# A change to a kernel

A Trainium2 kernel in raw Bass. Each change is traced through the code before it is run; then its result is given, and at the end why.

## The inputs

From the reference program:

~~~python
D_MODEL = 1024
BATCH = 1
SEQ = 512
DEPTH = 2
CHUNK = 64
N_META = 16
N_MIXERS = 2
D_FF = 4 * D_MODEL
EPS = 1e-6
M_HEADS = 8
M_DQK = D_MODEL // (2 * M_HEADS)
M_DV = D_MODEL // M_HEADS
M_QK = M_HEADS * M_DQK
M_V = M_HEADS * M_DV
M_IN = 2 * M_QK + 2 * M_V + 2 * M_HEADS
M_CHUNK = 64
A_HEADS = 8
A_DH = D_MODEL // (2 * A_HEADS)
A_DV = 2 * A_DH
Q_BLOCK = 128
SUBLN_EPS = 1e-5
N_MLSTM = (DEPTH + 1) // 2
N_DIFF = DEPTH // 2
kernel_name = "hybrid_mlstm_diffattn_stream_encoder"
_drawn_inputs = setup_inputs
def setup_inputs(seed: int = 0) -> dict:
    key = jax.random.key(seed)
    ks = jax.random.split(key, 16)
    nrm = jax.random.normal
    f32 = jnp.float32
    x = nrm(ks[0], (BATCH, SEQ, D_MODEL), f32)
    meta_tokens = nrm(ks[1], (N_META, D_MODEL), f32)
    norm_gains = 1.0 + 0.02 * nrm(ks[2], (DEPTH, 2, D_MODEL), f32)
    mlstm_w_in = nrm(ks[3], (N_MLSTM, D_MODEL, M_IN), f32) * D_MODEL ** -0.5
    ig_bias = 0.1 * nrm(ks[4], (N_MLSTM, M_HEADS), f32)
    fg_bias = jnp.linspace(3.0, 6.0, M_HEADS, dtype=f32)[None, :] + 0.1 * nrm(ks[5], (N_MLSTM, M_HEADS), f32)
    mlstm_b_gate = jnp.concatenate([ig_bias, fg_bias], axis=-1)
    mlstm_head_gain = 1.0 + 0.02 * nrm(ks[6], (N_MLSTM, M_V), f32)
    mlstm_w_out = nrm(ks[7], (N_MLSTM, M_V, D_MODEL), f32) * M_V ** -0.5
    diff_w_in = nrm(ks[8], (N_DIFF, D_MODEL, 3 * D_MODEL), f32) * D_MODEL ** -0.5
    diff_lambda = 0.1 * nrm(ks[9], (N_DIFF, 4, A_DH), f32)
    diff_head_gain = 1.0 + 0.02 * nrm(ks[10], (N_DIFF, A_HEADS * A_DV), f32)
    diff_w_out = nrm(ks[11], (N_DIFF, A_HEADS * A_DV, D_MODEL), f32) * (A_HEADS * A_DV) ** -0.5
    mlp_w_up = nrm(ks[12], (DEPTH, D_MODEL, D_FF), f32) * D_MODEL ** -0.5
    mlp_w_down = nrm(ks[13], (DEPTH, D_FF, D_MODEL), f32) * D_FF ** -0.5
    final_gain = 1.0 + 0.02 * nrm(ks[14], (D_MODEL,), f32)
    return {"x": x, "meta_tokens": meta_tokens, "norm_gains": norm_gains,
            "mlstm_w_in": mlstm_w_in, "mlstm_b_gate": mlstm_b_gate,
            "mlstm_head_gain": mlstm_head_gain, "mlstm_w_out": mlstm_w_out,
            "diff_w_in": diff_w_in, "diff_lambda": diff_lambda,
            "diff_head_gain": diff_head_gain, "diff_w_out": diff_w_out,
            "mlp_w_up": mlp_w_up, "mlp_w_down": mlp_w_down, "final_gain": final_gain}
def setup_inputs(seed=0):
    import zlib
    import numpy as np
    out = dict(_drawn_inputs(seed))
    spreads = {}
    factors = {'mlstm_head_gain': 5.08, 'diff_lambda': 8.0, 'diff_head_gain': 7.245, 'final_gain': 2.853}
    for name, (base, spread) in spreads.items():
        noise = np.random.default_rng([zlib.crc32(name.encode()), seed]).standard_normal(out[name].shape)
        drawn = base * np.exp(spread * noise) if base else spread * noise
        out[name] = __import__('jax').numpy.asarray(drawn.astype(out[name].dtype))
    for name, factor in factors.items():
        out[name] = (out[name] * factor).astype(out[name].dtype)
    return out
~~~

## The kernel

This version passes the check below. Parts that the changes do not touch are left out, as marked.

~~~python
from contextlib import ExitStack
import math
import concourse.bass as bass
from concourse import mybir
ALU = mybir.AluOpType
ACT = mybir.ActivationFunctionType
AX = mybir.AxisListType
F32 = mybir.dt.float32
F32R = mybir.dt.float32r
BF16 = mybir.dt.bfloat16
ds = bass.ds
P = 128
D = 1024
NMETA = 16
X = 512
T = NMETA + X
HALF = T // 2
CB = D // P
FF = 4096
GROUPS = FF // D
# ... lines 21 to 31 left out
RAW = 2
# ... lines 33 to 38 left out
PAIRS = 8 * GROUPS
def is_up(i):
    return 0 <= i < PAIRS and i % 8 < 4
def crossed(i):
    return is_up(i) and i >= PLAIN
PRODUCTS = ("A11", "A12", "S2", "S3", "S1", "S4", "A22")
def pe_order():
    for i in range(PAIRS):
        yield from [(i, e) for e in (PRODUCTS if crossed(i) else (0, 1))]
def counted(things):
    return {x: n + 1 for n, x in enumerate(things)}
DONE = counted(pe_order())
# ... lines 51 to 61 stand in the diff
FORM = {"S1": 0, "S2": 1, "S3": 2, "A22": 3}
UP_BANKS = [(0, 2, 4, 0), (4, 5, 4, 5)]
def bank_of(i, name):
    return (7 * (i % 8) + PRODUCTS.index(name)) % 8
def summed(i, sum_):
    return 7 * (RANK[i] - 1) + SUMS[sum_]
# ... lines 68 to 76 left out
DCOL = [sum(q[2] - q[1] for q in PIECES[:n]) for n in range(len(PIECES) + 1)]
DW = DCOL[-1]
D_FULL = DCOL[-2]
# ... lines 80 to 82 left out
B_SC, B_TR1, B_PV1 = (2, 4), 6, 7
# ... lines 84 to 112 left out
def exists(h):
    return not isinstance(h, int) or 0 <= h < HEADS
def program(nc, a, out):
    with ExitStack() as ctx:
# ... lines 117 to 140 left out
        raw = new("raw", [P, RAW, CB, 2 * P])
        tbuf = new("tbuf", [P, T])
        abuf_at = cursor[0]
        abuf = new("abuf", [P, T])
# ... lines 145 to 147 left out
        ones_r = new("ones_r", [P, P], F32R)
        ones = ones_r[:, :].bitcast(F32)
        head_mean = new("head_mean", [P, P], F32R)
# ... lines 151 to 167 left out
        sqh, sql = (place(n, [P, T], F32R, w0, limit) for n in ("sqh", "sql"))
        dmat = place("dmat", [P, DW], F32, w0, limit)
        phi, plo = (place(n, [P, DW], F32R, w0, limit) for n in ("phi", "plo"))
        dsum_at = w0[0]
        dsum = place("dsum", [P, T], F32, w0, limit)
        dsl = place("dsl", [P, T], F32R, [dsum_at], limit)
        dsh = place("dsh", [P, T], F32R, w0, limit)
        ks, qhs, qls, vh, vl, of, mbc, nmbc = (
            [place(f"{name}{par}", shape, dt, w0, limit) for par in range(2)]
            for name, shape, dt in (("ks", [P, T], F32R), ("qhs", [P, T], F32R), ("qls", [P, T], F32R),
                                    ("vh", [P, 5, P], F32R), ("vl", [P, 5, P], F32R), ("of", [P, T], F32), ("mbc", [P, T], F32),
                                    ("nmbc", [P, T], F32)))
# ... lines 180 to 187 left out
        hi, lo, lof = [], [], []
# ... lines 189 to 196 left out
        t1 = place("t1", [P, HALF], F32, w0, limit)
# ... lines 198 to 233 left out
        sqh1 = place("sqh1", [P, X], F32R, w0, limit)
        sql1 = place("sql1", [P, X], F32R, [abuf_at + 4 * NMETA], limit)
        hg = place("hg", [P, CB, X], F32, [y_at], y_end)
        fin = place("fin", [P, 4, D], F32, [arena], limit)
        ps = ctx.enter_context(nc.psum_tensor("ps", [P, 8, 512], F32))
        gate_rows = nc.dram_tensor("gate_rows", [2 * HEADS, T], F32).ap()
        def sem(name):
            return ctx.enter_context(nc.semaphore(name))
        def sems(names):
            return [sem(n) for n in names.split()]
        first_pe, first_act, first_dve = sems("first_pe first_act first_dve")
        raw_in = [sem(f"raw_in{i}") for i in range(RAW)]
        mrow_in = [sem(f"mrow_in{i}") for i in range(2)]
        nrow_in = [sem(f"nrow_in{i}") for i in range(2)]
        small_in, gains_in, more_in, meta_come, lamv_in, m_sent, nm_sent, out_sent = sems("small_in gains_in more_in meta_come lamv_in m_sent nm_sent out_sent")
        ones_made, consts, ident_made, gw_zero = sems(
            "ones_made consts ident_made gw_zero ")
        x_t, hx_rd = sems("x_t hx_rd ")
        split_hi, split_lo, unit_done, evac = sems("split_hi split_lo unit_done evac")
        h_ready, yh_done, y_ready, sq_done, acc_done, sum_done, ln_done, rb_ready = sems(
            "h_ready yh_done y_ready sq_done acc_done sum_done ln_done rb_ready")
        sqa_done, ah_done, a_ready = sems("sqa_done ah_done a_ready")
# ... lines 256 to 264 stand in the diff
        stack_hi, stack_lo, v_t, dexp, dready, emn_done = sems(
            "stack_hi stack_lo v_t dexp dready emn_done")
# ... lines 267 to 272 stand in the diff
        unit_in = [sem(f"unit_in{i}") for i in range(3)]
        half_in = sem("half_in")
        qhi_done, qlo_done, khi_done, klo_done, v_t1, vt_rd1, meta_t, meta_rd = sems(
            "qhi_done qlo_done khi_done klo_done v_t1 vt_rd1 meta_t meta_rd")
        pv_done1, pv_sq1, pv_rd1, ssq_done1, hln_done1, rs_rd1, z_mul1, zh_rd1 = sems(
            "pv_done1 pv_sq1 pv_rd1 ssq_done1 hln_done1 rs_rd1 z_mul1 zh_rd1")
        sc_done = [sem(f"sc_done{c}") for c in range(2)]
        max_done = [sem(f"max_done{c}") for c in range(2)]
        exp_done = [sem(f"exp_done{c}") for c in range(2)]
        rden_rd, e1_rd, attn_rd, at_t, at_rd, atl_rd = sems("rden_rd e1_rd attn_rd at_t at_rd atl_rd")
        mask_base, mask_half, mask_made, qm_done, vtl_rd1, metal_rd, vm_rd1, vm_dup, meta_dup = sems(
            "mask_base mask_half mask_made qm_done vtl_rd1 metal_rd vm_rd1 vm_dup meta_dup")
        lam_dve, lam_act = sems("lam_dve lam_act")
        hg_done, fsum, fln, frs, fmul_act, fmul_dve = sems("hg_done fsum fln frs fmul_act fmul_dve")
        out_t = [sem(f"out_t{i}") for i in range(2)]
        w_in0, w_in1 = a["mlstm_w_in"][0], a["diff_w_in"][0]
        w_out0, w_out1 = a["mlstm_w_out"][0], a["diff_w_out"][0]
        def columns(w, c0, n):
            return w.rearrange("(k p) m -> p k m", p=P)[:, :, ds(c0, n)]
# ... lines 292 to 313 left out
        def last_use(i, item):
            p = i - 2
# ... lines 316 to 323 stand in the diff
                return DONE[p, "A22" if m else "A12"]
            return DONE[p, m]
        block = ctx.enter_context(nc.Block())
        @block.sync
        def _(sp):
# ... lines 329 to 332 left out
            sp.dma_start(graw[:, :, :], columns(w_in0, GATE_COL, 16)).then_inc(small_in, 16)
            bg = a["mlstm_b_gate"].rearrange("l (g o) -> (l g) o", o=1)
            sp.dma_start(bias_i[:, :], bg[0:HEADS, :]).then_inc(small_in, 16)
            sp.dma_start(bias_f[FG_ROW:FG_ROW + HEADS, :], bg[HEADS:2 * HEADS, :]).then_inc(small_in, 16)
            load_x(1)
            def load(slot, src, split=None):
                if split is not None:
                    sp.wait_ge(split_lo, split)
                sp.dma_start(raw[:, slot, :, :], src).then_inc(raw_in[slot], 16)
# ... lines 342 to 347 left out
            def head0(h, split):
                for j in range(3):
# ... lines 350 to 355 left out
                    else:
                        sp.dma_start(raw[:, j // 2, :, P * (j % 2):P * (j % 2) + P],
                                     columns(w_in0, h * P + D * j, P)).then_inc(unit_in[j], 16)
            def out_weights(w, base):
                if base == U_OUT0:
                    sp.wait_ge(split_lo, base - 2)
# ... lines 362 to 368 left out
            def mlp(layer):
                up = a["mlp_w_up"][layer]
                down = a["mlp_w_down"][layer].rearrange("(g k p) m -> g p k m", k=CB, p=P)
                for i in range(PAIRS):
                    g, j = i // 8, i % 4
# ... lines 374 to 382 stand in the diff
            with sp.Fori(1, HEADS) as i:
                head0(i, i * 3 - 2)
# ... lines 385 to 391 stand in the diff
                    load_unit(j, columns(w_in1, i * P + D * j, P), i * 3 + (U_IN1 + j - 2))
# ... lines 393 to 396 left out
            for n in range(8):
                i, q = n // 2, n % 2
                sp.wait_ge(fmul_act, n + 1)
                sp.wait_ge(fmul_dve, n + 1)
                sp.dma_start(quarters(out[0, P * i:P * (i + 1), :])[:, :, q, :], quarters(fin[:, i, :])[:, :, q, :]).then_inc(out_sent, 16)
            sp.wait_ge(out_sent, 8 * 16)
        @block.gpsimd
        def _(pool):
# ... lines 405 to 454 left out
            for hd in range(-2, HEADS):
# ... lines 456 to 479 stand in the diff
            for par in range(2):
# ... lines 481 to 492 left out
            for par in (1, 0):
                if par == 0:
                    pool.wait_ge(m_done, N_DONE)
# ... lines 496 to 499 left out
            pool.wait_ge(mask_made, 10)
# ... lines 501 to 509 stand in the diff
                return nc.scalar.activation(o, i, ACT.Copy, scale=scale)
            def split(u, k, layer):
# ... lines 512 to 515 left out
                copy(wh[:, k, :, :], raw[:, k // 2, :, P * (k % 2):P * (k % 2) + P]).then_inc(split_hi, 1)
            def split_unit(u, j, layer, head):
# ... lines 518 to 521 left out
                copy(wh[:, j, :, :], raw[:, j // 2, :, P * (j % 2):P * (j % 2) + P]).then_inc(split_hi, 1)
            def norm_prep(n, b, spans):
# ... lines 524 to 526 left out
                nc.scalar.activation(abuf[:, t0:T], h[:, b, t0:T], ACT.Square).then_inc(sq_done, 1)
            def norm_factor(n, spans, bank=B_SUM):
                act.wait_ge(sum_done, n + 1)
                src = ps[:, bank:bank + 2, 0:HALF] if len(spans) == 2 else ps[:, bank, 0:X]
# ... lines 531 to 536 left out
            for n, (name, first) in enumerate((("mlstm_head_gain", "l"), ("diff_head_gain", "l"), ("final_gain", ""))):
                src = a[name].rearrange("l (c p) -> (l c) p" if first else "(c p) -> c p", p=P)
# ... lines 539 to 565 left out
            fg = slice(FG_ROW, FG_ROW + HEADS)
            act.wait_ge(gate_dve, 1)
            nc.scalar.activation(gabs[fg, :], gx[fg, :], ACT.Abs, bias=bias_f[fg, 0:1]).then_inc(gate_act, 1)
            act.wait_ge(gate_act, 1)
# ... lines 570 to 576 stand in the diff
                    act.wait_ge(first_pe, STEP["m_spread"])
# ... lines 578 to 583 stand in the diff
                    last = nc.scalar.activation(dmat[0:rows, DCOL[n]:DCOL[n + 1]], m, ACT.Exp,
                                                bias=ucol[0:rows, j, ds(n1, 1)], scale=-1.0)
                last.then_inc(dexp, 1)
            def row(par, pair):
                act.wait_ge(nrow_in[1 - par], pair * 16 + 16 * (par + 1))
                nc.scalar.activation(nmbc[1 - par][:, :], nmbc[1 - par][:, :], ACT.Exp, scale=2.0).then_inc(emn_done, 1)
            def step0(hd, par, pair):
                n1, nxt = hd + 1, exists(hd + 1)
                first = isinstance(hd, int) and hd < 0
                if exists(hd):
                    wait(act, pv_done, hd)
                    for n, (c0, c1) in enumerate(P_CUTS):
                        act.wait_ge(p_done, hd * len(P_CUTS) + (n + 1))
                        if c0 < D_FULL:
                            copy(phi[:, c0:c1], dmat[:, c0:c1]).then_inc(ph_done, 1)
                        else:
                            copy(p16[64:80, :], dmat[0:16, c0:c1])
# ... lines 601 to 607 stand in the diff
                    act.wait_ge(evac, hd * 3 + 3)
                    wait(act, w_done, hd)
                    nc.scalar.activation(tbuf[:, :], of[par][:, :], ACT.Abs).then_inc(lsig, 1)
                    act.wait_ge(lsig, hd * 3 + 1)
# ... lines 612 to 617 stand in the diff
                    copy(ks[1 - par][0:64, :], qkf[64:128, :])
                    copy(qhs[1 - par][0:64, :], qkf[0:64, :])
# ... lines 620 to 627 left out
                if exists(hd):
# ... lines 629 to 631 left out
                    for b, t0, t1 in ((B_ND, 0, QSPLIT), (B_ND + 1, QSPLIT, T)):
# ... lines 633 to 642 stand in the diff
                    nc.scalar.activation(acc[:, QSPLIT:T], ps[:, B_ND + 1, 0:T - QSPLIT], ACT.Square).then_inc(den_sq, 1)
                    if not nxt:
                        act.wait_ge(unit_done, U_OUT0)
                        split(U_OUT0 + 2, 2, 0)
                if nxt and not first:
# ... lines 648 to 696 left out
            def mlp(layer, spans):
# ... lines 698 to 700 left out
                def form_hi(i, group):
                    act.wait_ge(s_made, 4 * (ranks + RANK[i] - 1) + (3 if group == "S23" else 4))
                    act.wait_ge(m_done, items + last_use(i, "S3" if group == "S23" else "S4"))
                    rows = slice(8, 16) if group == "S23" else slice(16, 24)
                    copy(hi[1 - i % 2][:, rows, :], lof[1 - i % 2][:, rows, :]).then_inc(m_hi, 1)
# ... lines 706 to 714 stand in the diff
                    copy(t1[:, 0:w], ps[:, bank_of(i, "A11"), 0:w]).then_inc(t1_done, 1)
                def squares(i, m):
                    k = 2 * (i % 8) + m
                    b = 8 * (4 * layer + i // 8) + k
                    if crossed(i):
                        act.wait_ge(m_relu, 2 * (ranks + RANK[i] - 1) + m + 1)
                    else:
                        act.wait_ge(m_evac, layer * N_PLAIN + PLAINS[i, m])
                    wait(act, a_ready, b - 1)
                    nc.scalar.activation(ab[m][:, t0:T], tb[m][:, t0:T], ACT.Square).then_inc(sqa_done, 1)
                    nc.scalar.activation(ah[:, k, t0:T], tb[m][:, t0:T], ACT.Square).then_inc(ah_done, 1)
# ... lines 726 to 785 left out
            def scores(n, i, c):
# ... lines 787 to 791 left out
                src = ps[:, b, 0:w] if i < 3 else ps[:, b:b + 2, 0:HALF]
# ... lines 793 to 810 left out
            def step1(hd, par, pair):
# ... lines 812 to 838 left out
                        scores(hd * 4 + 1, 1, c)
# ... lines 840 to 851 stand in the diff
                    for c in range(2):
# ... lines 853 to 922 left out
        def _(dve):
# ... lines 924 to 954 left out
            def low(c):
# ... lines 956 to 994 left out
            V.tensor_tensor_scan(gb[:, :], gone[ig, :], glf[ig, :], 0.0, ALU.mult, ALU.add).then_inc(gate_dve, 1)
            dve.wait_ge(gate_dve, 5)
            V.scalar_tensor_tensor(gu[:, :], gi[:, :], bias_i[:, 0:1], gb[:, :], ALU.add, ALU.subtract).then_inc(gate_dve, 1)
            dve.wait_ge(gate_dve, 6)
            V.tensor_tensor_scan(gm[:, :], gu[:, :], gu[:, :], 0.0, ALU.max, ALU.max).then_inc(gate_dve, 1)
            def stacks_lo(n1, par):
# ... lines 1001 to 1003 left out
                V.tensor_tensor(qls[1 - par][0:64, :], q, qhs[1 - par][0:64, :].bitcast(F32),
                                ALU.subtract).then_inc(stack_lo, 1)
# ... lines 1006 to 1008 left out
            V.tensor_tensor(gnm[:, :], gb[:, :], gm[:, :], ALU.add).then_inc(gate_dve, 1)
            dve.wait_ge(gate_dve, 8)
# ... lines 1011 to 1029 stand in the diff
                if exists(hd):
                    dve.wait_ge(s_done, hd + 1)
                    dve.wait_ge(dready, hd + 1)
                    dm = dmat
                    V.scalar_tensor_tensor(dm[0:16, D_FULL:DW], ps[0:16, B_S0 + 3, 272:288], SCORE_SCALE,
                                           dm[0:16, D_FULL:DW], ALU.mult, ALU.mult).then_inc(p_done, 1)
# ... lines 1036 to 1041 left out
                    for n, (c0, c1) in enumerate(P_CUTS):
                        dve.wait_ge(ph_done, hd * len(P_CUTS) + (n + 1))
                        if c0 < D_FULL:
                            last = V.tensor_tensor(plo[:, c0:c1], dm[:, c0:c1], phi[:, c0:c1].bitcast(F32), ALU.subtract)
# ... lines 1046 to 1070 stand in the diff
                    V.tensor_tensor(acc[:, :], acc[:, :], nmbc[par][:, :], ALU.max).then_inc(x_rd, 1)
                if nxt and not first:
                    split(n1 * 3 + 3, 0)
                elif exists(hd) and not nxt:
                    split(U_OUT0 + 2, 2)
                if exists(hd):
# ... lines 1077 to 1080 left out
                    V.scalar_tensor_tensor(acc[:, QSPLIT:T], acc[:, QSPLIT:T], EPS, ps[:, B_ND + 1, 0:T - QSPLIT],
                                           ALU.mult, ALU.add).then_inc(t_rd, 1)
                if nxt and not first:
                    split(n1 * 3 + 4, 1)
                if exists(hd):
                    dve.wait_ge(hln_done, hd + 1)
                    dve.wait_ge(w_done, hd + 1)
                    V.scalar_tensor_tensor(acc[:, :], acc[:, :], -0.5, of[par][:, :], ALU.mult, ALU.add).then_inc(e_done, 1)
# ... lines 1089 to 1141 left out
            def mlp(layer, spans):
# ... lines 1143 to 1145 left out
                def form(i, name, after):
# ... lines 1147 to 1152 left out
                    if name == "S1":
                        dve.wait_ge(m_raw[i % 2], 16 * (PAIRS // 2 * layer + i // 2 + 1))
                    wait(dve, s_made, after and made + after)
                    dve.wait_ge(m_done, items + last_use(i, name))
                    V.tensor_tensor(f[:, out_rows, :], x, y, op).then_inc(s_made, 1)
                def form_lo(i, group):
                    dve.wait_ge(s_made, 4 * (ranks + RANK[i]))
                    dve.wait_ge(m_hi, layer * N_READY + READY[i, group])
# ... lines 1161 to 1166 stand in the diff
                    base = 7 * (ranks + RANK[i] - 1)
                    p = lambda product: ps[:, bank_of(i, product), 0:w]
                    first, second = slice(t0, mid), slice(mid, T)
                    if name == "C11":
                        dve.wait_ge(m_done, items + DONE[i, "A12"])
                        dve.wait_ge(t1_done, ranks + RANK[i])
                        wait(dve, ah_done, block_of(i, 0) - 1)
                        o, x, y = tb[0][:, first], t1[:, 0:w], p("A12")
                    elif name == "U2":
                        dve.wait_ge(m_done, items + DONE[i, "S2"])
                        wait(dve, c_done, base)
                        o, x, y = u2[:, 0:w], t1[:, 0:w], p("S2")
                    elif name == "U3":
                        dve.wait_ge(m_done, items + DONE[i, "S3"])
# ... lines 1181 to 1205 left out
                def evacuate(i, m):
                    dve.wait_ge(m_done, items + DONE[i, m])
                    src = plain_out(layer, i, m)
# ... lines 1209 to 1234 left out
                for i in range(PAIRS):
# ... lines 1236 to 1250 left out
                    if crossed(i):
                        total(i, "C11")
                    if crossed(i + 1):
                        form_lo(i + 1, "S14")
                    if crossed(i):
# ... lines 1256 to 1262 stand in the diff
                    if layer == 0 and i == PAIRS - 1:
                        split(U_IN1, 0)
                    if is_up(i) and not crossed(i):
# ... lines 1266 to 1268 left out
                        evacuate(i, 1)
# ... lines 1270 to 1276 stand in the diff
                    if crossed(i):
                        total(i, "C22")
                        total(i, "U4")
                    if after:
                        form(i + 2, "S1", 0)
# ... lines 1282 to 1357 left out
            def step1(hd, par, pair):
# ... lines 1359 to 1373 left out
                if exists(n1):
                    scaled(n1 * 3 + U_IN1, 0, SEQ, qf1[:, :],
# ... lines 1376 to 1381 stand in the diff
                    dve.wait_ge(qhi_done, n1 + 1)
                    for c in range(2):
                        b0, b1 = 64 * c, 64 - 64 * c
                        last = V.scalar_tensor_tensor(qst[1 - par][c][b1:b1 + 64, :], qf1[b0:b0 + 64, NMETA:T], SCORE_SCALE,
                                                      qst[1 - par][c][b0:b0 + 64, :].bitcast(F32), ALU.mult, ALU.subtract)
# ... lines 1387 to 1457 left out
        def _(pe):
            mm = nc.tensor.matmul
# ... lines 1460 to 1498 left out
            def weighted(par, passes, done):
                seen = set()
# ... lines 1501 to 1511 left out
            def step0(hd, par, pair):
                n1, nxt = hd + 1, exists(hd + 1)
                first = isinstance(hd, int) and hd < 0
                if exists(hd):
# ... lines 1516 to 1520 left out
                    for j, t0, t1, b, c in PIECES:
                        s0, rows = TILES0[j]
# ... lines 1523 to 1538 left out
                if nxt and not first:
                    part0(n1, 1, 0, CB)
                elif not nxt:
                    out_part0(1, 1, 5)
                if exists(hd):
# ... lines 1544 to 1551 stand in the diff
                else:
                    out_part0(1, 5, 7)
                if exists(hd):
# ... lines 1555 to 1562 stand in the diff
                if first:
                    pe.wait_ge(gate_dve, 6)
                    pe.wait_ge(rb_ready, 1)
                    for s, (t0, w) in enumerate(TILES0):
# ... lines 1567 to 1643 left out
            def mlp(layer, spans):
# ... lines 1645 to 1651 stand in the diff
                        plain_waits(i, m)
                    b, half = plain_bank(layer, i, m), 1 - i % 2
                    mh, ml = (yh, yl) if is_up(i) else (ah, al)
                    for kb in range(first, end):
# ... lines 1656 to 1659 left out
                        for n, (x, y) in enumerate(((hi, mh), (hi, ml), (lo, mh))):
                            for s, (c0, cw) in enumerate(spans):
                                last = mm(ps[:, b + s, 0:cw], x[half][:, 20 * m + kb, :], y[:, kb, c0:c0 + cw],
                                          start=(kb == 0 and n == 0), stop=(kb == CB - 1 and n == 2))
# ... lines 1664 to 1670 stand in the diff
                    if c >= 2:
                        pe.wait_ge(m_evac, plains + c - 1)
                    if crossed(i - 1) and m == 0:
                        pe.wait_ge(c_done, 7 * ranks + summed(i - 1, "U3" if layer == 1 and i == PAIRS - 4 else "U2"))
                    if layer == 1 and i in (PAIRS - 4, PAIRS - 3):
                        pe.wait_ge(c_done, 7 * ranks + summed(PAIRS - 5, (("U3", "U4"), ("C12", "C21"))[i - PAIRS + 4][m]))
                def product(i, name):
# ... lines 1678 to 1687 stand in the diff
                    if i == PLAIN and name == "S2":
                        pe.wait_ge(m_evac, plains + 4)
                        pe.wait_ge(tl_done, 4 * layer + 4)
                    if n >= 8 and i - i % 8 + (n - 8) // 7 >= PLAIN:
                        last, product_ = i - i % 8 + (n - 8) // 7, PRODUCTS[(n - 8) % 7]
                        if product_ == "A11":
                            pe.wait_ge(t1_done, ranks + RANK[last])
                        else:
                            pe.wait_ge(c_done, 7 * ranks + summed(last, FREED[product_]))
                    elif 4 <= n < 8:
                        u = 2 * (i - i % 8) - (2 if layer == 0 else 4) + ((n - 4) // 2 if layer == 0 else n - 4)
                        pe.wait_ge(m_evac, plains + PLAINS[u // 2, u % 2])
                    elif n == 0:
                        pe.wait_ge(c_done, 7 * (ranks + RANK[i] - 1))
# ... lines 1702 to 1770 left out
            def turn_meta(n, b=B_TR1):
# ... lines 1772 to 1774 left out
                    pe.wait_ge(exp_done[1], 4 * HEADS)
# ... lines 1776 to 1786 stand in the diff
                    pe.wait_ge(exp_done[0], 4 * HEADS)
                blocks(U_OUT1 + k, k, ah, al, SEQ, k, U_OUT1, kb0, kb1, z_block(1))
            def step1(hd, par, pair):
                n1, nxt = hd + 1, exists(hd + 1)
# ... lines 1791 to 1862 left out
                elif last_head:
                    out_part(1, 3, 5)
                if exists(hd):
                    if nxt:
# ... lines 1867 to 1873 stand in the diff
                    out_part(1, 6, 7)
# ... lines 1875 to 1888 left out
            mlp(1, SEQ)
# ... lines 1890 to 1896 stand in the diff
                    for n, (x, y) in enumerate(((hi, ah), (hi, al), (lo, ah))):
                        last = mm(ps[:, j % 2, 0:XH], x[half][:, 20 * m + kb, :], y[:, kb, c0:c0 + XH],
                                  start=(kb == 0 and n == 0), stop=(kb == CB - 1 and n == 2))
                last.then_inc(m_done, 1)
            def squares_sum(part, squares, first, end):
# ... lines 1902 to 1949 left out
~~~

## The check

Each version is built for the chip and then run in the instruction-level simulator with its race detector on. The run must end, and the outputs must be finite and agree with the reference within bounds. A version can fail by a data race, a semaphore race, a deadlock, NaN or inf, wrong values, a read of memory that it has not written, or a refusal by the build. The simulator fills memory that was never written with NaN and refuses most reads of bytes that still belong to an earlier tile.

## Change 1, to the kernel above

~~~diff
--- before.py
+++ after.py
@@ -51,11 +51,9 @@
 READY = counted((i, e) for i in range(PAIRS) for e in (("A1", "S23", "S14", "A22") if crossed(i) else (0, 1)))
 PLAINS = counted((i, m) for i in range(PAIRS) if not crossed(i) for m in range(2))
 RANK = counted(i for i in range(PAIRS) if crossed(i))
-LOW = counted((i, e) for i in range(PAIRS) for e in (("S23", "S14") if crossed(i) else (0, 1)))
 STEP = (counted(("gain_t", "meta_t0", "gate_mm", "u_t", "m_spread")) | counted(("hm_rd", "ym_hi", "ucol_rd"))
         | counted(("gain_rd", "ym_made", "gwh_done", "gw_ready", "ym_lo")))
-N_DONE, N_READY, N_PLAIN, N_CROSSED, N_LOW = (len(x) for x in (DONE, READY, PLAINS, RANK, LOW))
-NTH = {i: (n // 2 + 1) for n, i in enumerate(RANK)}
+N_DONE, N_READY, N_PLAIN, N_CROSSED = (len(x) for x in (DONE, READY, PLAINS, RANK))
 SUMS = {"C11": 1, "U2": 2, "U3": 3, "C22": 4, "U4": 5, "C12": 6, "C21": 7}
 FREED = {"A12": "C11", "S2": "U2", "S3": "U3", "S1": "U4", "S4": "C12", "A22": "C21"}
 SLOT = {"A11": 0, "A12": 1, "S2": 2, "S3": 3, "S1": 4, "S4": 5, "A22": 6}
@@ -256,9 +254,6 @@
         m_raw = [sem(f"m_raw{i}") for i in range(RAW)]
         m_hi, m_lo, s_made, m_done, c_done, m_relu, m_evac = sems("m_hi m_lo s_made m_done c_done m_relu m_evac")
         yt_done, t_made, th_done, tl_done, t1_done = sems("yt_done t_made th_done tl_done t1_done")
-        neg_done = sem("neg_done")
-        a1_low = [sem(f"a1_low{i}") for i in range(2)]
-        a22_low = [sem(f"a22_low{i}") for i in range(2)]
         gate_dve, gate_act = sems("gate_dve gate_act ")
         sq_hi, sq_lo, sq_hi1, sq_lo1 = sems("sq_hi sq_lo sq_hi1 sq_lo1")
         p_done, ph_done, vh_done, vl_done = sems("p_done ph_done vh_done vl_done")
@@ -267,6 +262,8 @@
         s_done, p_ready, pv_done, den_done, num_rd, den_sq, x_rd, ssq_done, t_rd = sems(
             "s_done p_ready pv_done den_done num_rd den_sq x_rd ssq_done t_rd")
         dsum_first, dsum_done, dsh_done, dsl_done = sems("dsum_first dsum_done dsh_done dsl_done")
+        sq_fold, sq_fold1 = sems("sq_fold sq_fold1")
+        fore, aft = slice(0, 64), slice(64, 128)
         lsig, w_done, hln_done, e_done, rs_rd, z_mul, zh_rd, z_ready = sems(
             "lsig w_done hln_done e_done rs_rd z_mul zh_rd z_ready")
         x_in = [sem(f"x_in{i}") for i in range(4)]
@@ -316,8 +313,6 @@
             if crossed(p):
                 return DONE[p, item]
             return DONE[p, 1 if item in ("S4", "A22") else 0]
-        def low_count(layer, i):
-            return 16 * (N_CROSSED // 2 * layer + NTH[i])
         def last_plain_use(i, m):
             p = i - 2
             if crossed(p):
@@ -374,9 +369,7 @@
                     if i < 2:
                         sp.wait_ge(split_lo, (U_OUT0, U_OUT1)[layer] + (6, 8)[i])
                     else:
-                        sp.wait_ge(m_lo, layer * N_LOW + LOW[i - 2, "S14" if crossed(i - 2) else 1])
-                        if crossed(i - 2):
-                            sp.wait_ge(a22_low[i % 2], low_count(layer, i - 2))
+                        sp.wait_ge(m_lo, layer * N_READY + READY[i - 2, "A22" if crossed(i - 2) else 1])
                     src = columns(up, g * D + 256 * j, 256) if is_up(i) else down[g, :, :, 256 * j:256 * j + 256]
                     sp.dma_start(raw[:, i % 2, :, :], src).then_inc(m_raw[i % 2], 16)
             head0(0, None)
@@ -385,7 +378,7 @@
             out_weights(w_out0, U_OUT0)
             mlp(0)
             for j in range(3):
-                sp.wait_ge(m_lo, LOW[PAIRS - 2 + j // 2, 1])
+                sp.wait_ge(m_lo, READY[PAIRS - 2 + j // 2, 1])
                 sp.dma_start(raw[:, j // 2, :, P * (j % 2):P * (j % 2) + P], columns(w_in1, D * j, P)).then_inc(unit_in[j], 16)
             with sp.Fori(1, HEADS) as i:
                 for j in range(3):
@@ -456,24 +449,6 @@
                 step0(hd, hd % 2, hd // 2)
             pool.wait_ge(z_ready, HEADS)
             pool.dma_start(lamv[:, :, :], a["diff_lambda"][0:1].broadcast_to([P, 4, DQK])).then_inc(lamv_in, 16)
-            def add_raw(layer, i, both):
-                seen = 2 * (layer * N_CROSSED + RANK[i])
-                if both:
-                    pool.wait_ge(neg_done, seen - 1)
-                    up, g, j = a["mlp_w_up"][layer], i // 8, i % 4
-                    src = columns(up, g * D + 256 * j, P)
-                    pool.dma_start(lo[1 - i % 2][:, 0:8, :], src, accum_op=ALU.add).then_inc(a1_low[i % 2], 16)
-                else:
-                    pool.wait_ge(neg_done, seen)
-                    pool.dma_start(lo[1 - i % 2][:, 24:28, :].bitcast(F32), raw[:, i % 2, 4:8, P:2 * P],
-                                   accum_op=ALU.add).then_inc(a22_low[i % 2], 16)
-            def low_mlp(layer):
-                for i in range(PAIRS):
-                    if crossed(i + 1):
-                        add_raw(layer, i + 1, False)
-                    if crossed(i + 2):
-                        add_raw(layer, i + 2, True)
-            low_mlp(0)
             pool.wait_ge(m_done, DONE[PAIRS - 5, "A22"])
             nc.gpsimd.memset(qmask[0:64, :], NEG)
             nc.gpsimd.memset(kmask[0:64, :], 1.0).then_inc(mask_base, 1)
@@ -501,9 +476,8 @@
             nc.gpsimd.memset(att_meta[:, :].bitcast(F32), 0.0).then_inc(mask_made, 1)
             with pool.Fori(0, HEADS - 1) as i:
                 pool.wait_ge(sq_hi1, i + 1)
-                nc.gpsimd.tensor_tensor(sql1[:, :], abuf[:, NMETA:T], sqh1[:, :].bitcast(F32),
+                nc.gpsimd.tensor_tensor(sqh1[aft, :], abuf[fore, NMETA:T], sqh1[fore, :].bitcast(F32),
                                         ALU.subtract).then_inc(sq_lo1, 1)
-            low_mlp(1)
         @block.scalar
         def _(act):
             def copy(o, i, scale=1.0):
@@ -570,7 +544,7 @@
             nc.scalar.activation(gexp[fg, :], gabs[fg, :], ACT.Exp, scale=-1.0).then_inc(gate_act, 1)
             act.wait_ge(gate_act, 2)
             nc.scalar.activation(gln[fg, :], gexp[fg, :], ACT.Ln, bias=1.0).then_inc(gate_act, 1)
-            def decays(n1, par, pair):
+            def decays(n1, par, pair, between=None):
                 wait(act, dsum_done, n1)
                 first = isinstance(n1, int) and n1 == 0
                 if first:
@@ -578,6 +552,8 @@
                 else:
                     act.wait_ge(mrow_in[1 - par], pair * 16 + 16)
                 for n, (j, t0, t1, _, _) in enumerate(PIECES):
+                    if n == 2 and between is not None:
+                        between()
                     rows = TILES0[j][1]
                     half = int(t0 >= QSPLIT)
                     m = ps[0:rows, half, t0 - QSPLIT * half:t1 - QSPLIT * half] if first else mbc[1 - par][0:rows, t0:t1]
@@ -601,7 +577,7 @@
                             copy(p16[0:16, :], dmat[0:16, c0:c1]).then_inc(ph_done, 1)
                 if nxt and not first:
                     split_unit(n1 * 3 + 2, 2, 0, n1)
-                if exists(hd):
+                if exists(hd) and not nxt:
                     act.wait_ge(dsum_done, hd + 1)
                     copy(dsh[:, :], dsum[:, :]).then_inc(dsh_done, 1)
                 if exists(hd):
@@ -612,6 +588,9 @@
                     nc.scalar.activation(tbuf[:, :], tbuf[:, :], ACT.Exp, scale=-1.0).then_inc(lsig, 1)
                     act.wait_ge(lsig, hd * 3 + 2)
                     nc.scalar.activation(tbuf[:, :], tbuf[:, :], ACT.Ln, bias=1.0).then_inc(lsig, 1)
+                if exists(hd) and nxt:
+                    act.wait_ge(dsum_done, hd + 1)
+                    copy(dsh[fore, :], dsum[fore, :]).then_inc(dsh_done, 1)
                 if nxt:
                     act.wait_ge(evac, n1 * 3 + 1)
                     wait(act, s_done, hd)
@@ -633,10 +612,14 @@
                         copy(nf[:, t0:t1], ps[:, b, 0:t1 - t0], gains[:, ds(hd + 32, 1)])
                         last = nc.scalar.activation(abuf[:, t0:t1], ps[:, b, 0:t1 - t0], ACT.Square)
                     last.then_inc(num_rd, 1)
-                    act.wait_ge(num_rd, hd + 1)
-                    copy(sqh[:, :], abuf[:, :]).then_inc(sq_hi, 1)
+                    if not nxt:
+                        act.wait_ge(num_rd, hd + 1)
+                        copy(sqh[:, :], abuf[:, :]).then_inc(sq_hi, 1)
+                def folded_hi():
+                    act.wait_ge(sq_fold, hd + 1)
+                    copy(sqh[fore, :], abuf[fore, :]).then_inc(sq_hi, 1)
                 if nxt and not first:
-                    decays(n1, par, pair)
+                    decays(n1, par, pair, folded_hi)
                 if exists(hd):
                     act.wait_ge(den_done, hd + 1)
                     nc.scalar.activation(acc[:, 0:QSPLIT], ps[:, B_ND, 0:QSPLIT], ACT.Square)
@@ -706,9 +689,10 @@
                 def natural_hi(i, both):
                     act.wait_ge(m_raw[i % 2], 16 * (PAIRS // 2 * layer + i // 2 + 1))
                     act.wait_ge(m_done, items + last_use(i, "A12" if both else "A22"))
-                    rows, src = (slice(0, 8), raw[:, i % 2, :, 0:P]) if both else (slice(24, 28), raw[:, i % 2, 4:8, P:2 * P])
-                    copy(hi[1 - i % 2][:, rows, :], src).then_inc(m_hi, 1)
-                    copy(lo[1 - i % 2][:, rows, :], src, -1.0).then_inc(neg_done, 1)
+                    if both:
+                        copy(hi[1 - i % 2][:, 0:8, :], raw[:, i % 2, :, 0:P]).then_inc(m_hi, 1)
+                    else:
+                        copy(hi[1 - i % 2][:, 24:28, :], raw[:, i % 2, 4:8, P:2 * P]).then_inc(m_hi, 1)
                 def snap(i):
                     act.wait_ge(m_done, items + DONE[i, "A11"])
                     wait(act, c_done, 7 * (ranks + RANK[i] - 1) - 7 + SUMS["U2"])
@@ -840,12 +824,16 @@
                 if exists(hd - 1):
                     act.wait_ge(pv_done1, hd)
                     nc.scalar.activation(abuf[:, NMETA:T], ps[:, B_PV1, :], ACT.Square).then_inc(pv_sq1, 1)
-                    act.wait_ge(pv_sq1, hd)
-                    copy(sqh1[:, :], abuf[:, NMETA:T]).then_inc(sq_hi1, 1)
+                    if not exists(hd):
+                        act.wait_ge(pv_sq1, hd)
+                        copy(sqh1[:, :], abuf[:, NMETA:T]).then_inc(sq_hi1, 1)
                     wait(act, z_ready, hd + (HEADS - 1))
                     copy(zf[:, :], ps[:, B_PV1, :], gains[:, ds(hd + 39, 1)]).then_inc(pv_rd1, 1)
                 if exists(hd):
                     turned(hd, hd * 4, 0)
+                if exists(hd) and exists(hd - 1):
+                    act.wait_ge(sq_fold1, hd)
+                    copy(sqh1[fore, :], abuf[fore, NMETA:T]).then_inc(sq_hi1, 1)
                 if exists(n1):
                     act.wait_ge(evac, n1 * 3 + (U_IN1 + 1))
                     wait(act, sc_done[1], hd * 4)
@@ -1011,19 +999,20 @@
             V.tensor_scalar(gnm[:, :], gnm[:, :], -1.0, NM_MAX, ALU.mult, ALU.min).then_inc(gate_dve, 1)
             def blk(t, j):
                 return t[:, ds(j, 1), :].rearrange("p o t -> p (o t)")
-            def column_sums(hd):
+            def column_sums(hd, fold):
                 d = dsum
                 at = lambda n: dmat[:, DCOL[n]:DCOL[n + 1]]
                 wait(dve, den_done, hd)
                 V.tensor_tensor(d[:, 128:256], dmat[:, 128:256], at(1), ALU.add)
                 V.tensor_copy(d[:, 0:128], dmat[:, 0:128])
                 V.tensor_tensor(d[:, 256:528], at(2), at(4), ALU.add).then_inc(dsum_first, 1)
-                dve.wait_ge(dsum_first, hd * 3 + 1)
+                dve.wait_ge(dsum_first, hd * 4 + 1)
                 V.tensor_tensor(d[:, 256:528], d[:, 256:528], at(5), ALU.add).then_inc(dsum_first, 1)
-                dve.wait_ge(dsum_first, hd * 3 + 2)
+                dve.wait_ge(dsum_first, hd * 4 + 2)
                 V.tensor_tensor(d[:, 384:528], d[:, 384:528], at(3), ALU.add).then_inc(dsum_first, 1)
-                dve.wait_ge(dsum_first, hd * 3 + 3)
-                V.tensor_tensor(d[0:16, 512:528], d[0:16, 512:528], dmat[0:16, D_FULL:DW], ALU.add).then_inc(dsum_done, 1)
+                dve.wait_ge(dsum_first, hd * 4 + 3)
+                V.tensor_tensor(d[0:16, 512:528], d[0:16, 512:528], dmat[0:16, D_FULL:DW],
+                                ALU.add).then_inc(dsum_first if fold else dsum_done, 1)
             def step0(hd, par, pair):
                 n1, nxt = hd + 1, exists(hd + 1)
                 first = isinstance(hd, int) and hd < 0
@@ -1046,25 +1035,37 @@
                         else:
                             V.tensor_tensor(p16[32:48, :], dm[0:16, c0:c1], p16[0:16, :].bitcast(F32), ALU.subtract)
                     last.then_inc(p_ready, 1)
-                    column_sums(hd)
+                    column_sums(hd, nxt)
                     if nxt:
                         scaled(n1 * 3, 0, ALL, qkf[:, :])
+                        dve.wait_ge(dsum_first, hd * 4 + 4)
+                        V.tensor_tensor(dsum[fore, :], dsum[fore, :], dsum[aft, :], ALU.add).then_inc(dsum_done, 1)
                         split(n1 * 3 + 2, 2)
-                    dve.wait_ge(dsh_done, hd + 1)
-                    V.tensor_tensor(dsl[:, :], dsum[:, :], dsh[:, :].bitcast(F32), ALU.subtract).then_inc(dsl_done, 1)
+                    if not nxt:
+                        dve.wait_ge(dsh_done, hd + 1)
+                        V.tensor_tensor(dsl[:, :], dsum[:, :], dsh[:, :].bitcast(F32), ALU.subtract).then_inc(dsl_done, 1)
                     dve.wait_ge(lsig, hd * 3 + 3)
                     V.scalar_tensor_tensor(of[par][:, :], of[par][:, :], 0.0, tbuf[:, :], ALU.min, ALU.subtract).then_inc(w_done, 1)
+                    if nxt:
+                        dve.wait_ge(dsh_done, hd + 1)
+                        V.tensor_tensor(dsh[aft, :], dsum[fore, :], dsh[fore, :].bitcast(F32), ALU.subtract).then_inc(dsl_done, 1)
                 if first:
                     split(3, 0)
                     scaled(2, 0, ALL, of[0][:, :], ps[:, 4:6, 0:HALF])
                 elif nxt:
                     stacks_lo(n1, par)
-                if exists(hd):
+                if exists(hd) and not nxt:
                     dve.wait_ge(sq_hi, hd + 1)
                     V.tensor_tensor(sql[:, :], abuf[:, :], sqh[:, :].bitcast(F32), ALU.subtract).then_inc(sq_lo, 1)
+                elif exists(hd):
+                    dve.wait_ge(num_rd, hd + 1)
+                    V.tensor_tensor(abuf[fore, :], abuf[fore, :], abuf[aft, :], ALU.add).then_inc(sq_fold, 1)
                 if nxt and not first:
                     wait(dve, v_t, n1)
                     scaled(n1 * 3 + 1, 1, ALL, vf0[:, :])
+                if exists(hd) and nxt:
+                    dve.wait_ge(sq_hi, hd + 1)
+                    V.tensor_tensor(sqh[aft, :], abuf[fore, :], sqh[fore, :].bitcast(F32), ALU.subtract).then_inc(sq_lo, 1)
                 if exists(hd):
                     dve.wait_ge(den_sq, hd + 1)
                     dve.wait_ge(emn_done, hd + 1)
@@ -1161,6 +1162,11 @@
                     rows = slice(8, 16) if group == "S23" else slice(16, 24)
                     V.tensor_tensor(lo[1 - i % 2][:, rows, :], lof[1 - i % 2][:, rows, :],
                                     hi[1 - i % 2][:, rows, :].bitcast(F32), ALU.subtract).then_inc(m_lo, 1)
+                def natural_lo(i, both):
+                    dve.wait_ge(m_hi, layer * N_READY + READY[i, "A1" if both else "A22"])
+                    rows, src = (slice(0, 8), raw[:, i % 2, :, 0:P]) if both else (slice(24, 28), raw[:, i % 2, 4:8, P:2 * P])
+                    V.tensor_tensor(lo[1 - i % 2][:, rows, :], src, hi[1 - i % 2][:, rows, :].bitcast(F32),
+                                    ALU.subtract).then_inc(m_lo, 1)
                 def block_of(i, m):
                     return 8 * (4 * layer + i // 8) + 2 * (i % 8) + m
                 def total(i, name):
@@ -1256,7 +1262,9 @@
                         total(i, "U2")
                     if is_up(i - 1):
                         act_lo(i - 1, 1)
-                    if not crossed(i + 1) and 1 <= i < PAIRS - 1:
+                    if crossed(i + 1):
+                        natural_lo(i + 1, False)
+                    elif 1 <= i < PAIRS - 1:
                         plain_lo(layer, i + 1, 1)
                     if crossed(i):
                         total(i, "U3")
@@ -1270,7 +1278,9 @@
                     elif not is_up(i) and not in_tail(layer, i):
                         evacuate(i, 0)
                     after = crossed(i + 2)
-                    if not after and i + 2 < PAIRS:
+                    if after:
+                        natural_lo(i + 2, True)
+                    elif i + 2 < PAIRS:
                         plain_lo(layer, i + 2, 0)
                     elif layer == 0 and i == PAIRS - 1:
                         split(U_IN1 + 1, 1)
@@ -1376,6 +1386,9 @@
                            ps[:, 4 if isinstance(hd, int) and hd < 0 else B_Q1, :])
                 if exists(hd):
                     weights(hd, hd * 4 + 1, 1)
+                    if exists(hd - 1):
+                        dve.wait_ge(pv_sq1, hd)
+                        V.tensor_tensor(abuf[fore, NMETA:T], abuf[fore, NMETA:T], abuf[aft, NMETA:T], ALU.add).then_inc(sq_fold1, 1)
                     turned_lo(hd * 4, 0)
                     maxima(hd * 4 + 2, 2)
                 if exists(n1):
@@ -1544,8 +1557,9 @@
                     pe.wait_ge(num_rd, hd + 1)
                     pe.wait_ge(dsl_done, hd + 1)
                     for b, t0, t1 in ((B_ND, 0, QSPLIT), (B_ND + 1, QSPLIT, T)):
-                        for m, d in enumerate((dsh, dsl)):
-                            last = mm(ps[:, b, 0:t1 - t0], ones_r[:, :], d[:, t0:t1], start=(m == 0), stop=(m == 1))
+                        last = mm(ps[:, b, 0:t1 - t0], ones_r[:, :], dsh[:, t0:t1], start=True, stop=nxt)
+                        if not nxt:
+                            last = mm(ps[:, b, 0:t1 - t0], ones_r[:, :], dsl[:, t0:t1], start=False, stop=True)
                     last.then_inc(den_done, 1)
                 if nxt:
                     part0(n1, 2, 0, 4)
@@ -1555,8 +1569,9 @@
                     pe.wait_ge(den_sq, hd + 1)
                     pe.wait_ge(sq_lo, hd + 1)
                     for b, t0, t1 in ((B_ND, 0, QSPLIT), (B_ND + 1, QSPLIT, T)):
-                        for m, sq in enumerate((sqh, sql)):
-                            last = mm(ps[:, b, 0:t1 - t0], head_mean[:, :], sq[:, t0:t1], start=(m == 0), stop=(m == 1))
+                        last = mm(ps[:, b, 0:t1 - t0], head_mean[:, :], sqh[:, t0:t1], start=True, stop=nxt)
+                        if not nxt:
+                            last = mm(ps[:, b, 0:t1 - t0], head_mean[:, :], sql[:, t0:t1], start=False, stop=True)
                     last.then_inc(ssq_done, 1)
                 if nxt and not first:
                     part0(n1, 2, 4, CB)
@@ -1645,7 +1660,7 @@
                 t0, w = mlp_shape(layer)
                 mid = t0 + w
                 items, ranks, norm = layer * N_DONE, layer * N_CROSSED, 2 * layer + 1
-                low, plains = layer * N_LOW, layer * N_PLAIN
+                ready, plains = layer * N_READY, layer * N_PLAIN
                 u_out = (U_OUT0, U_OUT1)[layer]
                 def plain(i, m, first, end):
                     if first == 0:
@@ -1664,7 +1679,7 @@
                     if end == CB:
                         last.then_inc(m_done, 1)
                 def plain_waits(i, m):
-                    pe.wait_ge(m_lo, low + LOW[i, m])
+                    pe.wait_ge(m_lo, ready + READY[i, m])
                     c = PLAINS[i, m] - 1
                     if i < 2:
                         pe.wait_ge(evac, u_out + 5 + 2 * i + m)
@@ -1678,10 +1693,8 @@
                     n = 7 * (i % 8) + PRODUCTS.index(name)
                     bank = n % 8
                     if name in ("A11", "S2", "S1", "A22"):
-                        if name in ("S2", "S1"):
-                            pe.wait_ge(m_lo, low + LOW[i, {"S2": "S23", "S1": "S14"}[name]])
-                        else:
-                            pe.wait_ge((a1_low if name == "A11" else a22_low)[i % 2], low_count(layer, i))
+                        group = {"A11": "A1", "S2": "S23", "S1": "S14", "A22": "A22"}[name]
+                        pe.wait_ge(m_lo, ready + READY[i, group])
                     if i == PLAIN and name == "A11":
                         pe.wait_ge(ln_done, norm + 1)
                         pe.wait_ge(evac, u_out + 8)
@@ -1776,11 +1789,12 @@
                 for i in range(4):
                     last = nc.tensor.transpose(ps[0:NMETA, b, P * i:P * (i + 1)], attn[:, i, 0:NMETA], ident[:, :])
                 last.then_inc(meta_t, 1)
-            def squares(n):
+            def squares(n, folded):
                 pe.wait_ge(pv_rd1, n + 1)
                 pe.wait_ge(sq_lo1, n + 1)
-                for m, sq in enumerate((sqh1, sql1)):
-                    last = mm(ps[:, B_PV1, :], head_mean[:, :], sq[:, :], start=(m == 0), stop=(m == 1))
+                last = mm(ps[:, B_PV1, :], head_mean[:, :], sqh1[:, :], start=True, stop=folded)
+                if not folded:
+                    last = mm(ps[:, B_PV1, :], head_mean[:, :], sql1[:, :], start=False, stop=True)
                 last.then_inc(ssq_done1, 1)
             def out_part(k, kb0, kb1):
                 if kb0 == 0 and k == 2:
@@ -1867,7 +1881,7 @@
                         pe.wait_ge(evac, n1 * 3 + (U_IN1 + 1))
                     scores(hd * 4 + 3, 3, par)
                 if exists(hd - 1):
-                    squares(hd - 1)
+                    squares(hd - 1, exists(hd))
                 if not exists(hd) and exists(hd - 1):
                     out_part(3, 4, 6)
                     out_part(0, 6, 7)
@@ -1890,7 +1904,7 @@
             def tail(j, part):
                 i, m = tail_unit(j)
                 if part == 0:
-                    pe.wait_ge(m_lo, N_LOW + LOW[i, m])
+                    pe.wait_ge(m_lo, N_READY + READY[i, m])
                 pe.wait_ge(m_evac, tail_count(2 * N_PLAIN - TAIL, part, j - 2))
                 c0, half = NMETA + XH * part, 1 - i % 2
                 for kb in range(CB):
~~~

### Trace

1. The hunks in order.
- Constants: `LOW`, `N_LOW` and `NTH` go; `READY` and `N_READY` remain.
- Semaphores: `neg_done`, `a1_low` and `a22_low` go; `sq_fold`, `sq_fold1`, `fore = slice(0, 64)` and `aft = slice(64, 128)` arrive.
- `low_count` goes. SP's reload of `raw` waits on `m_lo` counted by `READY`, and so do the three layer-1 unit loads.
- Pool: `add_raw` and `low_mlp` go. The `sq_lo1` loop writes `sqh1[aft]`.
- ACT: `decays` takes `between`, run at piece 2. The `dsh` copy becomes the `fore` half, placed after the `lsig` chain, when `nxt`. The `sqh` copy moves to `folded_hi`. `natural_hi` loses its negated copies. Step1's `sqh1` copy is halved and moved.
- DVE: `column_sums` has four `dsum_first` steps when folding. Folds are added on `dsum`, `abuf`, and `abuf` in step1. Lows go to `dsh[aft]` and `sqh[aft]`; `natural_lo` is added.
- PE: one matmul replaces two in den, ssq and `squares` when folded; `m_lo` waits are counted by `READY`.

2. Removed accumulate DMAs: who now writes `lo` rows 0:8 and 24:28? `natural_lo` writes them as `src` minus `hi`, after `m_hi >= layer * N_READY + READY[i, ...]`. ACT's copy that raises this count first waits `m_done` for `last_use(i, "A12")` or `"A22"`, so PE has finished with the old contents of those rows. The DVE write inherits that order, and no reader is left without a writer.

3. Does the `m_lo` order match `READY`? For a crossed unit the table runs A1, S23, S14, A22. On DVE, trip i issues `form_lo(i + 1, "S14")`, then `natural_lo(i + 1, False)`, and later `natural_lo(i + 2, True)`. So for unit i+2, A1 comes at the end of trip i, S14 then A22 in trip i+1. The S23 call is in an omitted range, but it must precede S14 as it did under `LOW`. The plain item 1 of a non-crossed unit from unit 2 on takes the `elif` branch, and one increment still meets each entry.

4. SP's reload of a slot in `raw` waits for A22 of unit i-2. That is the last read of that slot by the lows, and `natural_lo` there waited on ACT's copy through `m_hi`. The A1 low is earlier in the same count. This ordering closes.

5. `dsum_first` by hand. Head 0: increments 1, 2, 3, then the fourth from the `[0:16, 512:528]` add, since `fold` is true; the fold waits `hd * 4 + 4` = 4. Head 1: waits 5, 6, 7, 8. Head 7 does not fold: its base is 28, its waits are 29, 30, 31, and its last add raises `dsum_done` to 8. The fold raises `dsum_done` to hd+1 for heads 0 to 6. The counts agree.

6. Can the moved `dsh` copy lock ACT and DVE? DVE does `scaled`, the fold, `split`, then waits `lsig`. ACT performs the `lsig` chain, then waits `dsum_done`, already raised. DVE raises `w_done` and then waits `dsh_done`. Neither side waits on something behind its own block. PE waits `dsl_done`, raised by the `dsh[aft]` write, which itself follows the `fore` copy. Overwriting `dsh` is held back by `wait(dve, den_done, hd)` in `column_sums`.

7. `folded_hi`: ACT raises `num_rd`, enters `decays`, and at piece 2 waits `sq_fold >= hd + 1`. DVE raises it after `stacks_lo`, which depends only on ACT's earlier stack copies, and after `num_rd`. Then ACT raises `sq_hi`, DVE writes `sqh[aft]` and raises `sq_lo`. No cycle appears in the printed lines.

8. Is the folded sum right in value? Partitions 0:64 hold the rounded folded values and 64:128 the residues. A matmul with `ones_r` over 128 partitions sums both. `head_mean` does the same if its entries are all equal; its fill is in an omitted range, but it serves a mean over a 128-wide head. The head without a successor keeps the two-matmul form, matched by `stop=nxt`.

9. Step1: `sq_fold1` gets to hd when `pv_sq1 >= hd`. ACT copies `sqh1[fore]`, Pool writes `sqh1[aft]` on `sq_hi1 >= i + 1`, for seven trips, i.e. heads 0 to 6; the last uses the full form. PE waits `sq_lo1 >= n + 1`. ACT performs `turned` before waiting for the fold, and DVE folds after `weights` but before `turned_lo`, so this does not lock either.

10. Operand legality of the low writes. `V.tensor_tensor(dsh[aft, :], dsum[fore, :], dsh[fore, :]...)` has both inputs starting at partition 0 and an output at 64. The kernel already has this form in `p16[32:48, :]` from `dm[0:16]` and `p16[0:16]`. Pool's `sqh1[aft]` write likewise has both inputs at 0.

11. Operand legality of the folds. `V.tensor_tensor(dsum[fore, :], dsum[fore, :], dsum[aft, :], ALU.add)` has inputs in SBUF that start at partitions 0 and 64. The same holds for `abuf[fore, :], abuf[aft, :]` with `sq_fold`, and for `abuf[fore, NMETA:T], abuf[aft, NMETA:T]` with `sq_fold1`. Is either input in PSUM, or at an equal start? No: `dsum` is placed in SBUF with `[P, T]`, and `abuf` is `new("abuf", [P, T])`. The Trainium skill (VectorE: DVE Perf Modes) states that the compiler back end compares the start partitions of the SBUF inputs of `tensor_tensor` and refuses the instruction with NCC_IBIR297 when they differ. The case is met three times.

12. Is there a printed line that makes the rule inapplicable? The older `qst` write keeps equal input starts: it takes `qf1[b0:b0 + 64]` and `qst[b0:b0 + 64]` and shifts only the output. Nothing printed pairs two SBUF inputs at 0 and 64 before this change. The same page also describes such an instruction as one that can hang with a later unwaited one, so it is a hazard on the chip apart from the build.

13. Weighing. Counts, order and values hold in the printed lines. The three folds carry an operand pair that the build is expected to refuse before any simulation, on every schedule. The forecast is a refusal by the build at the `dsum` or `abuf` fold; the remaining doubt is whether the build applies that comparison to this kernel.

Verdict before the run: the build refuses it (chance of passing: 21 in 100).

### Result

The version failed with a data race.

~~~text
RaceCondition: Serialization hazard (Vector (DVE) instruction with SBUF inputs in different quadrants then Vector (DVE) read through the second SBUF read interface): the earlier instruction is DVE instruction #61 and engine DVE is only synchronized with DVE instructions through #59 when the current instruction issues; the earlier instruction's two SBUF tensor inputs start in different quadrants (groups of 32 partitions), the current one has two SBUF tensor inputs or may run in a two-port perf mode (trn2: and reads a quadrant of the earlier one's second input), and the engine does not wait until it is empty before any instruction after the earlier one, the current one included: it can hang.
Earlier instruction:
I-2692 : DVE TensorTensor wait:S[dsum_first]>=4 out=[dt.float32@dsum_85_set:[[528, 64], [1, 528]]] in=[dt.float32@dsum_85_set:[[528, 64], [1, 528]], dt.float32@dsum_85_set+33792:[[528, 64], [1, 528]]] op=AluOpType.add  update:S[dsum_done]++1
Current instruction:
I-2694 : DVE TensorTensor wait:S[split_hi]>=6 out=[dt.float32r@wl_55_set+2048:[[4096, 128], [1, 1024]]] in=[dt.float32@raw_56_set+2048:[[4096, 128], [256, 8], [1, 128]], dt.float32@wh_54_set+2048:[[4096, 128], [1, 1024]]] op=AluOpType.subtract  update:S[split_lo]++1
~~~

## Trying a fix

Step 12 names this hang hazard, and step 11 lists its three folds. Here I-2692, the `dsum` fold raising `dsum_done`, precedes I-2694, the `split` subtract, whose `split_hi` wait does not cover it. Each fold needs a DVE wait on its own increment.

~~~diff
--- before.py
+++ after.py
@@ -1041,4 +1041,5 @@
                         dve.wait_ge(dsum_first, hd * 4 + 4)
                         V.tensor_tensor(dsum[fore, :], dsum[fore, :], dsum[aft, :], ALU.add).then_inc(dsum_done, 1)
+                        dve.wait_ge(dsum_done, hd + 1)
                         split(n1 * 3 + 2, 2)
                     if not nxt:
@@ -1061,4 +1062,5 @@
                     dve.wait_ge(num_rd, hd + 1)
                     V.tensor_tensor(abuf[fore, :], abuf[fore, :], abuf[aft, :], ALU.add).then_inc(sq_fold, 1)
+                    dve.wait_ge(sq_fold, hd + 1)
                 if nxt and not first:
                     wait(dve, v_t, n1)
@@ -1390,4 +1392,5 @@
                         dve.wait_ge(pv_sq1, hd)
                         V.tensor_tensor(abuf[fore, NMETA:T], abuf[fore, NMETA:T], abuf[aft, NMETA:T], ALU.add).then_inc(sq_fold1, 1)
+                        dve.wait_ge(sq_fold1, hd)
                     turned_lo(hd * 4, 0)
                     maxima(hd * 4 + 2, 2)
~~~

Each wait stands directly behind its fold, so no later DVE instruction can issue before the fold has finished. The counts match: `dsum_done` and `sq_fold` reach `hd + 1`, and `sq_fold1`, first raised at head 1, reaches `hd`. DVE waits only for its own earlier instruction, so no cycle arises. The run reached the race detector, which suggests that the build accepts the operands. A fault hidden in step1 or in the changed `m_lo` order remains possible. Chance of passing: 85 in 100.

The patched version passed the check.

The run confirms that the first wait, on `dsum_done`, cures the reported fault; the version was not run on a chip. "Each fold needs a DVE wait on its own increment" is too wide. After `sq_fold`, DVE already waits on `sq_hi`, which ACT raises only after that fold, so this wait matters only if the `scaled` between, whose body is left out, is a partner. The waits on `sq_fold` and `sq_fold1` were not tested alone.

## Why change 1 failed

By the Trainium skill's VectorE page (VectorE: DVE Perf Modes), a Vector instruction whose two SBUF inputs start in different quadrants must have finished, or a held instruction must come after it, before another reads a quadrant of its second input through the second SBUF read interface. Before the change, no printed DVE instruction had such an input pair. The page's trn2 clause is met, so a chip could hang too; not run.

The trace in hindsight. Steps 11 and 12 found the right operand pair, but step 13 drew the wrong consequence. It took the NCC_IBIR297 refusal as the build's answer. The simulator run reached the fold, and the patched version keeps all three folds, so this check's build accepts the pair. The page attributes the refusal to the compiler back end.

Step 12 mentioned the hang, "with a later unwaited one", yet never looked for that instruction. Step 6 even listed "the fold, `split`, then waits `lsig`", but tested it only for deadlock. The printed lines show no wait on `dsum_done` by DVE before `split`. So step 13 was also wrong to say that the order holds in the printed lines.

The other folds should have been traced on to the next wait that covers them. After `sq_fold` only `scaled` stands before the `sq_hi` wait. After `sq_fold1` comes `turned_lo`, whose body is left out. The only failing run named neither, and the patched version put a wait behind both, so no run shown tells whether either needed one.

To carry over. When a change adds a VectorE instruction whose two SBUF inputs start in different quadrants, look for later VectorE instructions that have two SBUF inputs or may run in a two-port mode, and that read a quadrant of its second input through the second SBUF read interface. Before each of them there must be a wait, direct or through another engine, that covers the first instruction's completion, or an explicit DRAIN, or a held instruction after the first one; the later instruction may itself be the held one.
